# A change to a kernel

A Trainium2 kernel in Tile. Each change is traced through the code before it is run; then its result is given, and at the end why.

## The inputs

From the reference program:

~~~python
D_MODEL = 1024
BATCH = 1
SEQ = 1024
DEPTH = 1
CTX_LEN = 256
GRID_W = 64
D_MIX = 1024
HEAD_DIM = 64
N_Q_HEADS = 8
N_KV_HEADS = 2
Q_PER_KV = N_Q_HEADS // N_KV_HEADS
D_ATTN = N_Q_HEADS * HEAD_DIM
D_KV = N_KV_HEADS * HEAD_DIM
N_GM_GROUPS = 8
GM_GROUP_DIM = 64
D_GM = N_GM_GROUPS * GM_GROUP_DIM
CHUNK = 128
Q_BLOCK = 128
D_IN = D_ATTN + 2 * D_KV + 2 * D_GM
ROPE_THETA = 10000.0
N_EXPERTS = 16
CAPACITY_FACTOR = 2
EXPERT_FF = 2048
EPS = 1e-6
kernel_name = "hybrid_gqa_gmlp_ecmoe_dit_layer"
_drawn_inputs = setup_inputs
def setup_inputs(seed: int = 0) -> dict:
    key = jax.random.key(seed)
    ks = jax.random.split(key, 21)
    f32 = jnp.float32
    L = DEPTH
    def nrm(k, shape, s):
        return jax.random.normal(k, shape, f32) * s
    return {
        "x": nrm(ks[0], (BATCH, SEQ, D_MODEL), 1.0),
        "c": nrm(ks[1], (BATCH, D_MODEL), 1.0),
        "ctx": nrm(ks[2], (BATCH, CTX_LEN, D_MODEL), 1.0),
        "c_ctx": nrm(ks[3], (D_MODEL,), 1.0),
        "w_mod": nrm(ks[4], (L, D_MODEL, 6 * D_MODEL), D_MODEL ** -0.5),
        "b_mod": nrm(ks[5], (L, 6 * D_MODEL), 0.02),
        "g_mix": 1.0 + nrm(ks[6], (L, D_MODEL), 0.02),
        "g_ffn": 1.0 + nrm(ks[7], (L, D_MODEL), 0.02),
        "w_in": nrm(ks[8], (L, D_MODEL, D_IN), D_MODEL ** -0.5),
        "q_gain": 1.0 + nrm(ks[9], (L, HEAD_DIM), 0.02),
        "k_gain": 1.0 + nrm(ks[10], (L, HEAD_DIM), 0.02),
        "v_gain": 1.0 + nrm(ks[11], (L, D_GM), 0.02),
        "w_s": nrm(ks[12], (L, N_GM_GROUPS, CHUNK, CHUNK), CHUNK ** -0.5),
        "b_s": 1.0 + nrm(ks[13], (L, N_GM_GROUPS, CHUNK), 0.02),
        "w_out": nrm(ks[14], (L, D_MIX, D_MODEL), D_MIX ** -0.5),
        "w_router": nrm(ks[15], (L, D_MODEL, N_EXPERTS), D_MODEL ** -0.5),
        "w1": nrm(ks[16], (L, N_EXPERTS, D_MODEL, EXPERT_FF), D_MODEL ** -0.5),
        "w3": nrm(ks[17], (L, N_EXPERTS, D_MODEL, EXPERT_FF), D_MODEL ** -0.5),
        "w2": nrm(ks[18], (L, N_EXPERTS, EXPERT_FF, D_MODEL), EXPERT_FF ** -0.5),
        "g_final": 1.0 + nrm(ks[19], (D_MODEL,), 0.02),
    }
def setup_inputs(seed=0):
    import zlib
    import numpy as np
    out = dict(_drawn_inputs(seed))
    spreads = {}
    factors = {'ctx': 4.481,
     'g_mix': 2.947,
     'g_ffn': 2.778,
     'q_gain': 8.0,
     'k_gain': 8.0,
     'v_gain': 4.111,
     'b_s': 3.405,
     'g_final': 2.832}
    for name, (base, spread) in spreads.items():
        noise = np.random.default_rng([zlib.crc32(name.encode()), seed]).standard_normal(out[name].shape)
        drawn = base * np.exp(spread * noise) if base else spread * noise
        out[name] = __import__('jax').numpy.asarray(drawn.astype(out[name].dtype))
    for name, factor in factors.items():
        out[name] = (out[name] * factor).astype(out[name].dtype)
    return out
~~~

## The kernel

This version passes the check below. Parts that the changes do not touch are left out, as marked.

~~~python
from contextlib import ExitStack
from itertools import chain, cycle
import concourse.bass as bass
import concourse.tile as tile
from concourse import mybir
from concourse._compat import with_exitstack
F32 = mybir.dt.float32
F32R = mybir.dt.float32r
BF = mybir.dt.bfloat16
I32 = mybir.dt.int32
AF = mybir.ActivationFunctionType
OP = mybir.AluOpType
AX = mybir.AxisListType
PSUM = bass.MemoryType.PSUM
P = 128
D = 1024
# ... lines 17 to 20 left out
NK = NT + NC
DJ = D // P
HD = 64
NQ = 8
NKV = 2
QPK = NQ // NKV
# ... lines 27 to 37 left out
def layer(ctx: ExitStack, tc: tile.TileContext, a, out, dbg=None):
    nc = tc.nc
    dbg = dbg or {}
    def pool(name, bufs=1, side=None, **kw):
        return tc.alloc_tile_pool(name=name, bufs=bufs, side=side, reuse_waits="tile", **kw)
    acc = tc.dram_tile([S, D], F32, name="acc")
    xn2d = tc.dram_tile([S, D], F32, name="xn2d")
    consts = pool("consts")
    rawp = pool("rawp", 2, side="right")
    whl = pool("whl", 6, side="right")
    def w_pair():
        return [[whl.tile([P, 2, 512], F32R, name=n) for n in ("whi", "wlo")] for _ in range(2)]
    def w_part(pair, jj):
        return [w[:, jj % 2, :] for w in pair[jj // 2]]
    ident = consts.tile([P, P], F32, name="ident")
    nc.gpsimd.memset(ident, 1.0)
    nc.gpsimd.affine_select(out=ident, in_=ident, compare_op=OP.is_equal, fill=0.0, base=0,
                            pattern=[[-1, P]], channel_multiplier=1)
    sel4 = consts.tile([4, 2], F32, name="sel4")
    nc.vector.tensor_add(sel4, ident[:4, 0:2], ident[:4, 2:4])
# ... lines 58 to 67 left out
    csil = consts.tile([P, DJ, 2], F32, name="csil")
    c4 = consts.tile([P, DJ, 4], F32R, name="c4")
    modc = consts.tile([P, 16, 2], F32, name="modc")
    modl = consts.tile([P, 32], F32, name="modl")
    B1, B2 = modc[:, 0:8, :], modl[:, 8:16]
    G1 = consts.tile([P, DJ, 2], F32, name="G1")
    G2 = consts.tile([P, DJ], F32, name="G2")
    wr = consts.tile([P, DJ, NE], F32, name="wr")
# ... lines 76 to 82 left out
    HA = [mixp.tile([P, 2, DJ, P], F32R, name=f"H{i}") for i in range(2)]
    gms = pool("gms")
    def gm_tiles(dt):
        return [gms.tile([P, 2048], dt, name=f"gm{i}") for i in range(2)]
    kvp = pool("kvp")
    K1 = kvp.tile([P, NKV, NK * P], F32R, name="K1")
    V = kvp.tile([P, NK * NKV, HD], F32, name="V")
# ... lines 90 to 92 left out
    HL = [kvp.tile([P, 4, DJ, P], F32R, name="HL0")]
    def h1_tiles(dt):
        return [kvp.tile([P, 4, DJ, P], dt, name=n) for n in ("HL1", "HH1")]
    def h_part(w, t):
        return (HA[t // 2][:, t % 2] if t < 4 else HH1[:, t - 4]) if w == 0 else HL[t // 4][:, t % 4]
    psA = pool("psA", 1, space=PSUM)
    xs = pool("xs", 1, side="right")
    mS = tc.manual_schedule()
    mS.__enter__()
    vecs = xs.tile([NV, P], F32, name="vecs")
# ... lines 103 to 105 left out
    pv = psA.tile([P, 512], F32, name="tp", bufs=3)
    nc.tensor.transpose(pv[:, :16], vecs[:16], ident[:16, :16])
    nc.scalar.activation(csil.rearrange("p j i -> p i j"), pv[:, :16].rearrange("p (i j) -> p i j", i=2), AF.Silu)
    nc.vector.tensor_copy(c4[:, :, 0:2], csil)
    nc.vector.tensor_sub(c4[:, :, 2:4], csil, c4[:, :, 0:2].bitcast(F32))
    def split_to(hi, lo, src, eng=None):
        nc.scalar.copy(hi, src)
        (eng or nc.vector).tensor_tensor(lo, src, hi.bitcast(F32), op=OP.subtract)
    XS = {}
    gm4 = gm_tiles(F32)
    def x_load(kt):
        XS[kt] = gm4[kt // 2 - 2][:, kt % 2 * D:(kt % 2 + 1) * D] if 4 <= kt < 8 else xs.tile(
            [P, D], F32, name="x", bufs=4)
        nc.sync.dma_start(XS[kt], a["x"][kt * P:(kt + 1) * P, :] if kt < NT else
                          a["ctx"][(kt - NT) * P:(kt - NT + 1) * P, :])
    def x_prep(kt):
        x = XS[kt]
        jk = xs.tile([P, D], BF, name="jk")
        r = xs.tile([P, 1], F32, name="r", bufs=3)
        nc.scalar.activation(jk, x, AF.Square, accum_out=r)
        rsqrt_mean(r, r, D, 1)
        yield
        nc.vector.tensor_scalar(x, x, r, None, op0=OP.mult)
        yield
    def x_steps(kts):
        gs = [x_prep(kt) for kt in kts]
        next(gs[0])
        for g, g2 in zip(gs, gs[1:] + [iter(())]):
            next(g2, None)
# ... lines 135 to 183 stand in the diff
        w = w.rearrange("p t j c -> p (t j c)").rearrange("p (n a b) -> p n a b", n=2, a=4)
        wraw += [w[:, 0], w[:, 1]]
    wraw += [rawp.tile([P, 4, 512], F32, name="raw") for _ in range(2)]
    CB = (2, 3, 0, 1)
    def mod_load(n):
        nc.sync.dma_start(wraw[n], rows(a["w_mod"], n % 2 * 512, 512, CB[n // 2] * 512, 512))
    def mod_rows(n):
        jh = n % 2
        if jh == 0:
            XS["pr"] = psA.tile([P, 512], F32, name="pj", bufs=4)
        pr = XS["pr"]
        pair = w_pair()
        if n < 7:
            for h in range(2):
                split_to(*pair[h], wraw[n][:, h * 2:h * 2 + 2, :])
        for jj in range(4):
            j = jh * 4 + jj
            wh, wl = w_part(pair, jj)
            if n == 7:
                split_to(wh, wl, wraw[n][:, jj, :])
            nc.tensor.matmul(pr[:4, :], c4[:, j, :], wh, start=(j == 0), stop=False)
            nc.tensor.matmul(pr[:4, :], c4[:, j, :], wl, start=False, stop=(j == DJ - 1))
    def mod_columns(n, pr):
        mr = xs.tile([P, 512], F32, name="h", bufs=2)[:4]
        nc.vector.tensor_copy(mr, pr[:4, :])
        for b in range(4):
            nc.tensor.matmul(pm1[:, CB[n] * 4 + b, :], mr[:, b * P:(b + 1) * P], sel4, start=True, stop=True)
    for n in range(2):
        mod_load(n)
    for r0, nr, src in ((16, 8, "g_mix"), (24, 8, "g_ffn"), (32, 48, "b_mod"), (80, 8, "b_s"), (88, 8, "g_final")):
# ... lines 214 to 220 stand in the diff
        mod_rows(n)
        if n == 2:
            pv = psA.tile([P, 512], F32, name="tp", bufs=3)
            nc.tensor.transpose(pv[:, :NV], vecs, ident[:NV, :NV])
            nc.vector.tensor_copy(colv, pv[:, :NV])
            gmixc, gffnc, bmodc, bsc, gfc = (colv[:, i:j] for i, j in ((16, 24), (24, 32), (32, 80), (80, 88), (88, 96)))
        if n % 2 == 0 and n:
            mod_columns(n // 2 - 1, pr)
        pr = XS["pr"]
        if n == 3:
            rkv = wraw[2]
# ... lines 232 to 251 stand in the diff
    for jh in range(2):
        nc.sync.dma_start(wraw[jh], rows(a["w_in"], jh * 512, 512, c0, 512))
# ... lines 254 to 260 stand in the diff
    cosT, sinT = (pa.tile([P, NT, 32], F32, name=n) for n in ("cosT", "sinT"))
    qgb = pa.tile([P, 2, 32], F32, name="qgb")
    kgb = pa.tile([P, HD], F32, name="kgb")
    vgb = pa.tile([P, 512], F32, name="vgb")
    wsT = pa.tile([P, 8, P], F32, name="wsT")
    kraw = pa.tile([P, NK, NKV, HD], F32, name="kraw")
    for kt in (8, 9):
# ... lines 268 to 278 stand in the diff
    nc.sync.dma_start(sinT, a["sin_t"])
    nc.sync.dma_start(kgb, bcast(a["k_gain"], HD))
    nc.sync.dma_start(vgb, bcast(a["v_gain"], 512))
    wsr = pq_.tile([P, 8, P], F32, name="kr")
    nc.sync.dma_start(wsr, a["w_s"].rearrange("g i j -> i g j"))
    NS = 3 * NT
    C0 = (768 + 512, 768, 0)
    plan = {}
    def at(s, k, f, *args):
        plan.setdefault((s, k), []).append((f, args))
    wst = [wb, [None, None], [None, None]]
    wrest = rawp.tile([P, 4, 512], F32, name="raw")
    def w_load(n, jh, jj):
        r0 = jh * 512 + jj * P
        nc.sync.dma_start(wrest[:, jj, :], a["w_in"][r0:r0 + P, C0[n]:C0[n] + 512])
    def w_split(n, jh, jj):
        if jj == 0:
            wst[n][jh] = w_pair()
        split_to(*w_part(wst[n][jh], jj), wrest[:, jj, :], nc.vector if jh and jj % 2 == 0 else nc.gpsimd)
    for n in (1, 2):
        s0 = (n - 1) * NT
        for jj in range(4):
# ... lines 301 to 306 left out
    def g_load(n):
        if n < 64:
            cb, j = divmod(n, DJ)
            nc.sync.dma_start(wg[:, n % 4, :], a["w_mod"][j * P:(j + 1) * P, 2048 + cb * 512:2560 + cb * 512])
    def g_unit(n):
        cb, j = divmod(n, DJ)
        if n < 64:
            if j == 0:
                gs[cb] = pq_.tile([P, 512], F32, name="g", bufs=2)
                nc.scalar.activation(gs[cb], wg[:, n % 4, :], AF.Copy, scale=csil[:, 0, 0:1])
# ... lines 317 to 320 left out
        if j == 2 and cb:
            gs["pm"] = psA.tile([P, 512], F32, name="pk", bufs=1)
            for b_ in range(4):
                nc.tensor.matmul(gs["pm"][:, b_:b_ + 1], gs[cb - 1][:, b_ * P:(b_ + 1) * P], onec, start=True, stop=True)
        if j == 4 and cb:
            c = (cb - 1) * 4
            nc.vector.tensor_tensor(modl[:, c:c + 4], gs["pm"][:, :4], bmodc[:, 16 + c:20 + c], op=OP.add)
# ... lines 328 to 338 left out
    def k_norm(step):
        kv = kraw.rearrange("p t g d -> p (t g) d")
        if step == 0:
            ks["big"] = pq_.tile([P, NK, NKV, HD], F32, name="big")
            ks["ss"] = pq_.tile([P, NK * NKV], F32, name="kss")
            nc.scalar.activation(ks["big"], kraw, AF.Square)
        big, ss = ks["big"], ks["ss"]
        if step == 1:
            nc.vector.tensor_reduce(out=ss, in_=big.rearrange("p t g d -> p (t g) d"), axis=AX.X, op=OP.add)
            rsqrt_mean(ss, ss, HD, NK * NKV)
        if step == 2:
            nc.vector.tensor_tensor(kv, kv, ss.unsqueeze(2).to_broadcast([P, NK * NKV, HD]), op=OP.mult)
        if step == 3:
            nc.vector.tensor_tensor(kv, kv, kgb[:, None, :].to_broadcast([P, NK * NKV, HD]), op=OP.mult)
        if step == 4:
            ks["kr"] = pq_.tile([P, NT, NKV * 2, 32], F32, name="kr")
        tk = big.rearrange("p t g d -> p (t g d)")[:, :NT * 128].rearrange("p (t g s i) -> p t g s i", t=NT, g=NKV, s=2)
        xk = kraw[:, :NT].rearrange("p t g (s i) -> p t g s i", s=2)
        sb = sinT.unsqueeze(2).to_broadcast([P, NT, NKV, 32])
        if step == 4:
            nc.vector.tensor_tensor(ks["kr"], kraw[:, :NT].rearrange("p t g (s i) -> p t (g s) i", s=2),
                                    cosT.unsqueeze(2).to_broadcast([P, NT, NKV * 2, 32]), op=OP.mult)
# ... lines 361 to 367 left out
    def k_pair(t2, step):
        if step == 0:
            kd = ks["kd"] = pq_.tile([P, 2, NKV, 2, HD], F32, name="vp")
            for s_ in range(2):
                kt = t2 * 2 + s_
                src = ks["kr"][:, kt].rearrange("p (g s) i -> p g (s i)", g=NKV) if kt < NT else kraw[:, kt]
                nc.vector.tensor_copy(kd[:, s_], src.unsqueeze(2).to_broadcast([P, NKV, 2, HD]))
        if step == 1:
            pk = psA.tile([P, 512], F32, name="tp", bufs=3)
            ks["pk"] = pk.rearrange("p (g t) -> p g t", g=NKV)
            for s_ in range(2):
                for g in range(NKV):
                    nc.tensor.transpose(pk[:, (g * 2 + s_) * P:(g * 2 + s_ + 1) * P],
                                        ks["kd"][:, s_, g].rearrange("p a d -> p (a d)"), ident)
        kc = K1[:, :, t2 * 2 * P:(t2 + 1) * 2 * P]
        if step == 2:
            nc.scalar.copy(kc, ks["pk"])
# ... lines 385 to 391 left out
    def ws_transposed():
        for h in range(2):
            pw = psA.tile([P, 512], F32, name="tp", bufs=3)
            for g in range(4):
                nc.tensor.transpose(pw[:, g * P:(g + 1) * P], wsr[:, h * 4 + g, :], ident)
            nc.scalar.copy(wsT[:, h * 4:h * 4 + 4, :], pw.rearrange("p (g i) -> p g i", g=4))
    at(0, 7, ws_transposed)
    ps = {}
    vst = {}
    def v_norm(t):
        vg = vst[t] = pq_.tile([P, 512], F32, name="vv", bufs=2)
        nc.scalar.activation(vg, ps[t], AF.Gelu)
# ... lines 404 to 412 left out
    def v_mix(t, hf):
        pm = vst["pm", hf] = psA.tile([P, 512], F32, name="tp", bufs=3).rearrange("p (g s d) -> p g s d", g=4, s=2)
# ... lines 415 to 428 left out
    gmt = gm_tiles(F32)
    gmall = [gmt[t // 4][:, t % 4 * 512:(t % 4 + 1) * 512] for t in range(NT)]
    def u_gate(s):
        u = pq_.tile([P, 512], F32, name="vv", bufs=2)
        nc.scalar.activation(u, ps[s], AF.Gelu)
# ... lines 434 to 444 left out
    def q_norm(t):
        if t == 0:
            qst["tmp"] = pq_.tile([P, NK, NKV, HD], F32, name="big").rearrange("p t g d -> p (t g d)")
        sq = qst["tmp"][:, :512]
        nc.scalar.activation(sq, ps[2 * NT + t] if t < LATE else qst[t].rearrange("p h d -> p (h d)"), AF.Square)
# ... lines 450 to 452 left out
    def q_gain(t):
# ... lines 454 to 458 left out
        if 3 <= t:
            for h in range(NQ):
                nc.scalar.activation(qn[:, h], ps[2 * NT + t][:, h * HD:(h + 1) * HD], AF.Copy,
                                     scale=qst["ss", t][:, h:h + 1])
        else:
            nc.vector.tensor_tensor(qn, ps[2 * NT + t].rearrange("p (h d) -> p h d", h=NQ),
# ... lines 465 to 483 left out
    def q_keep(t):
        qst[t] = V[:, (t - LATE) * NQ:(t - LATE + 1) * NQ]
        nc.scalar.copy(qst[t].rearrange("p h d -> p (h d)"), ps[2 * NT + t])
# ... lines 487 to 505 left out
    hflat = [w.rearrange("p t j c -> p (t j c)") for w in (HL[0], HL[1], HH1)]
    K2 = hflat[0][:, :2560].rearrange("p (g k) -> p g k", g=NKV)
    QAB = [[hflat[0][:, 2560:3072], hflat[0][:, 3072:3584]], [hflat[0][:, 3584:], hflat[1][:, 3584:]]]
    VH, VL = (hflat[i][:, :(1 + 2 * NK * NKV) * HD] for i in (1, 2))
    def k_second(g):
        nc.scalar.copy(K2[:HD, g], K1[:HD, g])
# ... lines 512 to 519 left out
    def v_split():
        hi, lo = (w.rearrange("p (b d) -> p b d", d=HD)[:, 1::2, :] for w in (VH, VL))
        split_to(hi, lo, V)
# ... lines 523 to 530 left out
    def head(u, psum, tags):
        ptile = lambda k: psum.tile([P, 512], F32, name=tags[k][0], bufs=tags[k][1])
        t, g = divmod(u, NKV)
        QA, QB = QAB[0][u % 2], QAB[1][u % 2]
        st = {}
        def double():
            h0, n = (0, NQ) if u == 0 else (g * QPK, QPK)
            nc.scalar.copy(QD[:, h0:h0 + n], qall[t][:, h0 * HD:(h0 + n) * HD].rearrange("p (h d) -> p h d", h=n).unsqueeze(
                2).to_broadcast([P, n, 2, HD]))
        def turn(s):
            if s == 0:
                st["pq"] = ptile(0)
            nc.tensor.transpose(st["pq"][:, s * P:(s + 1) * P], QD[:, g * QPK + HORD[s]].rearrange("p a d -> p (a d)"),
                                ident)
        def high():
            (nc.vector.tensor_copy if u else nc.scalar.copy)(QA, st["pq"])
# ... lines 547 to 566 left out
        def spread(h):
            if h == 0:
                st["pm"] = ptile(0)
            nc.tensor.transpose(st["pm"][:, h * P:(h + 1) * P], st["m4"][:, h:h + 1].to_broadcast([P, P]), ident)
        def done():
            (nc.vector.tensor_copy if u else nc.scalar.copy)(QB[HD:], st["pm"][HD:])
            U[u] = (QA, QB)
        return dict(double=double, turn=turn, high=high, low=low, most=most, top=top, spread=spread, done=done)
    def in_order(f):
        f["double"]()
        yield
        for s in range(QPK):
            f["turn"](s)
# ... lines 580 to 592 left out
    h0 = in_order(head(0, psA, (("tp", 3), ("tp", 3))))
    def head0(n):
        for _ in range(n):
            next(h0, None)
# ... lines 597 to 599 left out
    for s in range(NS):
        n, t = divmod(s, NT)
        p = ps[s] = psA.tile([P, 512], F32, name="pj", bufs=4)
        hh, hl = h_part(0, t), h_part(1, t)
        for j in range(DJ):
            hi, lo = w_part(wst[n][j // 4], j % 4)
            nc.tensor.matmul(p, hh[:, j, :], hi, start=(j == 0), stop=False)
            nc.tensor.matmul(p, hh[:, j, :], lo, start=False, stop=False)
            nc.tensor.matmul(p, hl[:, j, :], hi, start=False, stop=(j == DJ - 1))
            for f, args in plan.pop((s, j), ()):
                f(*args)
    for sk in sorted(plan):
        for f, args in plan[sk]:
            f(*args)
    for _ in h0:
        pass
    pa.release()
    pq_.release()
    pb_ = pool("pb", 1)
    q_keep(NT - 1)
    mS.__exit__(None, None, None)
    psA.release()
# ... lines 622 to 627 stand in the diff
    def row_form(psum, dst, cols, hf, bufs=2):
        pb = psum.tile([P, 512], F32, name="tp", bufs=bufs)
        for jj in range(4):
            j = hf * 4 + jj
            nc.tensor.transpose(pb[:, jj * P:(jj + 1) * P], cols[:, j:j + 1].to_broadcast([P, P]), ident)
        nc.scalar.copy(dst[:, hf * 512:(hf + 1) * 512], pb)
    def gates(step):
        if step == 0:
            U["pr"] = psB.tile([P, 512], F32, name="po", bufs=2)
        for j in range(step * 4, step * 4 + 4):
            nc.tensor.matmul(U["pr"][:, :NE], B2[:, j:j + 1].to_broadcast([P, P]), wr[:, j, :], start=(j == 0),
                             stop=(j == DJ - 1))
        if step == 1:
            nc.vector.tensor_copy(brow, U["pr"][:, :NE])
            nc.vector.scalar_tensor_tensor(G2, modl[:, 16:24], 1.0, gffnc, op0=OP.add, op1=OP.mult)
            nc.vector.tensor_tensor(wr, wr, G2.unsqueeze(2).to_broadcast([P, DJ, NE]), op=OP.mult)
    def scores(u, kt):
        QA, QB = U[u]
        g = u % NKV
        pst = psB.tile([P, 512], F32, name="st", bufs=2)
        nc.tensor.matmul(pst, K1[:, g, kt * P:(kt + 1) * P], QA, start=True, stop=False)
        nc.tensor.matmul(pst, K2[:, g, kt * P:(kt + 1) * P], QB, start=False, stop=True)
        pf = pb_.tile([P, 512], F32, name="pf", bufs=4)
        nc.scalar.activation(pf, pst, AF.Exp, scale=HD ** -0.5)
        return pf
    def halves(pf):
        ph = pb_.tile([P, 512], F32R, name="ph", bufs=LAG)
        nc.scalar.copy(ph, pf)
        pl = pb_.tile([P, 512], F32R, name="pl", bufs=LAG)
        nc.gpsimd.tensor_tensor(pl, pf, ph.bitcast(F32), op=OP.subtract)
        return ph, pl
    def values(u, k, ph, pl, o):
        t, g = divmod(u, NKV)
        if k == 0 and o == 0:
            U["po", u] = psB.tile([P, 512], F32, name="po", bufs=2)
        b = (k * NKV + g) * 2 * HD
        blk = slice(b, b + 2 * HD) if o else slice(b + HD, b + 3 * HD)
        sl = slice(o * 256, (o + 1) * 256)
        for n, (st, mv) in enumerate(((VH, ph), (VL, ph), (VH, pl))):
            nc.tensor.matmul(U["po", u][:, sl], st[:, blk], mv[:, sl], start=(k == 0 and o == 0 and n == 0),
                             stop=(k == NK - 1 and n == 2), skip_group_check=True)
    def divide(u):
        t, g = divmod(u, NKV)
        po = U.pop(("po", u))
        del U[u]
        rec = pb_.tile([P, 256], F32, name="rec", bufs=1)
        nc.scalar.copy(rec[:HD], po[HD:, 0:256])
        nc.scalar.copy(rec[HD:], po[:HD, 256:512])
# ... lines 676 to 683 left out
    def w_out(cb, jh, later=None):
        raw = rawp.tile([P, 4, 512], F32, name="raw")
        nc.sync.dma_start(raw, rows(a["w_out"], jh * 512, 512, cb * 512, 512))
        if later is not None:
            later.append(raw)
            return
        pair = wob[cb][jh] = w_pair()
        for jj in range(4):
            hi, lo = w_part(pair, jj)
            nc.scalar.copy(hi, raw[:, jj, :])
            yield
            nc.vector.tensor_sub(lo, raw[:, jj, :], hi.bitcast(F32))
            yield
    wlast = []
    NU = NT * NKV
    LAG = 5
    parts = {}
    side = chain(w_out(0, 0), q_late(NT - 2), w_out(0, 1), q_late(NT - 1), w_out(1, 0), w_out(1, 1, wlast))
    CT, CP = {}, {"ps": psB}
    def c_load(t, step):
        if step == 0:
            CT["x", t] = CP["p"].tile([P, D], F32, name="xr", bufs=3)
            nc.sync.dma_start(CT["x", t], a["x"][t * P:(t + 1) * P, :])
        if step == 1:
            m = (raw5 if t else rawp).tile([P, 2, DJ, P], F32R, name="raw")
            mh, ml = CT["m", t] = m[:, 0], m[:, 1]
            split_to(mh[:, :4, :], ml[:, :4, :], qall[t].rearrange("p (j t) -> p j t", j=4), nc.gpsimd)
        if step == 2:
            CT["g"] = CP["ps"].tile([P, 512], F32, name="tp", bufs=2 if t else 1)
            for jj in range(4):
                nc.tensor.transpose(CT["g"][:, jj * P:(jj + 1) * P], gmall[t][:, jj * P:(jj + 1) * P], ident)
        mh, ml = CT["m", t] if step else (None, None)
        if step == 3:
            nc.scalar.copy(mh[:, 4:, :], CT["g"].rearrange("p (j t) -> p j t", j=4))
        if step == 4:
            nc.vector.tensor_sub(ml[:, 4:, :], CT["g"].rearrange("p (j t) -> p j t", j=4), mh[:, 4:, :].bitcast(F32))
    C_AT = 12
    HEAD = {(0, 0): (("turn", 0), ("turn", 1)), (0, 1): (("turn", 2), ("turn", 3), ("high",), ("low",)),
            (1, 1): (("most", 0),), (2, 0): (("most", 1),), (2, 1): (("most", 2),), (3, 0): (("most", 3),),
# ... lines 723 to 729 stand in the diff
        if (kt, half) == (6, 0) and u + 2 < NU:
            H[u + 2] = head(u + 2, psB, (("tp", 1), ("ap", 3)))
            H[u + 2]["double"]()
        if u and (kt, half) in SIDE:
# ... lines 734 to 739 stand in the diff
    H = {1: head(1, psB, (("tp", 1), ("ap", 3)))}
    for i in range(NU * NK + LAG):
        u, kt = divmod(i, NK)
        if fresh:
            parts[i - 1] = halves(fresh)
        fresh = scores(u, kt) if i < NU * NK else None
        place(u, kt, 0)
        next(fin, None)
        if i >= LAG:
            values(*divmod(i - LAG, NK), *parts[i - LAG], 0)
        place(u, kt, 1)
        if i >= LAG:
            v, k = divmod(i - LAG, NK)
            values(v, k, *parts.pop(i - LAG), 1)
            if k == NK - 1:
                fin = divide(v)
                next(fin)
        if i >= NU * NK - C_AT and (i - NU * NK + C_AT) % 2 == 0 and i < NU * NK - C_AT + 8:
            c_load(0, 1 + (i - NU * NK + C_AT) // 2)
    for _ in fin:
        pass
    for _ in side:
        pass
    for t in range(NT):
        dump(f"o{t}", qall[t])
    mB.__exit__(None, None, None)
# ... lines 766 to 772 stand in the diff
    rt = pool("rt", side="right")
    pe_ = pool("pe", 1, side="right")
    psC = pool("psC", 1, space=PSUM)
# ... lines 776 to 782 stand in the diff
                            pattern=[[1, P]], channel_multiplier=-1)
    ones_bf = pc_.tile([P, P], BF, name="ones_bf")
    nc.vector.memset(ones_bf, 1.0)
    slots = rt.tile([P, CAP], BF, name="slots")
    nc.gpsimd.iota(slots, pattern=[[1, CAP]], base=1, channel_multiplier=0, allow_small_or_imprecise_dtypes=True)
    info = rt.tile([P, NT, NE, 5], BF, name="info")
    pos = rt.tile([P, NT, NE], BF, name="pos")
    for t in range(NT):
        nc.vector.memset(info[:, t, :, 0:1], float(t))
    pio = pc_.tile([P, 1], F32, name="pio")
    nc.gpsimd.iota(pio, pattern=[[0, 1]], base=0, channel_multiplier=1, allow_small_or_imprecise_dtypes=True)
# ... lines 794 to 809 left out
    def sort_chunk(t, src):
# ... lines 811 to 818 left out
        for q in range(4):
            (nc.scalar.copy if q == 3 else nc.vector.tensor_copy)(x[:, q * 32:(q + 1) * 32], l[q * 32:q * 32 + NE, :])
# ... lines 821 to 843 left out
    def c_proj(t, k, j):
        j0, n = c_cuts(t)[k]
        if j == 0:
            CT["ps", k] = psC.tile([P, 512], F32, name="pj", bufs=3)
        ps, (mh, ml) = CT["ps", k][:, :n * P], CT["m", t]
        c0 = j0 % 4 * P
        hi, lo = (w[:, c0:c0 + n * P] for w in w_part(wob[j0 // 4][j // 4], j % 4))
        nc.tensor.matmul(ps, mh[:, j, :], hi, start=(j == 0), stop=False)
        nc.tensor.matmul(ps, mh[:, j, :], lo, start=False, stop=False)
        nc.tensor.matmul(ps, ml[:, j, :], hi, start=False, stop=(j == DJ - 1))
    def c_half(t, k):
# ... lines 855 to 858 left out
        y = CT["ps", k][:, :n * P]
        nc.vector.tensor_tensor(y, y, gt1b[:, j0 * P:(j0 + n) * P], op=OP.mult)
# ... lines 861 to 864 left out
    def c_mean(t, k):
        sq = CT["sq", t]
        if k == 0:
            nc.vector.tensor_scalar(sq[:, 0:1], sq[:, 0:1], 1.0, D * EPS, op0=OP.mult, op1=OP.add)
        else:
# ... lines 870 to 874 left out
            nc.vector.tensor_scalar(sq[:, 1:2], sq[:, k:k + 1], sq[:, 0:1], 1.0 / D, op0=OP.add, op1=OP.mult)
            nc.gpsimd.tensor_tensor(sq[:, 2:3], sq[:, 1:2], mhalf[:, :1], op=OP.pow)
    def c_norm(t):
        xr = CT["x", t]
        nc.sync.dma_start(acc[t * P:(t + 1) * P, :], xr)
        xn = pc_.tile([P, D], F32, name="xn", bufs=2)
        nc.scalar.mul(xn, xr, CT["sq", t][:, 2:3])
        nc.sync.dma_start(xn2d[t * P:(t + 1) * P, :], xn)
    def c_turn(t, k):
        CT["t"] = psC.tile([P, 512], F32, name="tp", bufs=2)
        j0, n = c_cuts(t)[k]
        for jj in range(n):
            nc.tensor.transpose(CT["t"][:, jj * P:(jj + 1) * P], CT["x", t][:, (j0 + jj) * P:(j0 + jj + 1) * P], ident)
    def c_copy(t, k):
        n = c_cuts(t)[k][1]
        CT["xT"] = pc_.tile([P, 4, P], F32, name="xT", bufs=2)
        nc.scalar.copy(CT["xT"][:, :n], CT["t"][:, :n * P].rearrange("p (j t) -> p j t", j=n))
    def c_logits(t, k):
        if k == 0:
            CT["pl", t] = psC.tile([P, 512], F32, name="pr", bufs=3)
        j0, n = c_cuts(t)[k]
        for jj in range(n):
            j = j0 + jj
            nc.tensor.matmul(CT["pl", t][:, :NE], CT["xT"][:, jj, :], wr[:, j, :], start=(j == 0), stop=(j == DJ - 1))
    def c_soft(t, step):
        if step == 0:
# ... lines 901 to 904 left out
            nc.scalar.activation(lg, lg, AF.Exp, bias=st[:, 0:1], accum_out=st[:, 1:2])
# ... lines 906 to 909 left out
        if step == 2:
            dst = pc_.tile([P, 32], F32, name="adl", bufs=2)
            nc.vector.transpose(dst, affs32[:, t:t + 2, :].rearrange("p t e -> p (t e)"))
            if t == NT - 1:
                CT["last"] = sort_chunk(t, dst)
            else:
                CT["run"] = chain(CT["run"], sort_chunk(t, dst))
    def c_sort(n):
        for _ in range(n):
            next(CT["run"], None)
    pools = {"raw1": rawp, "raw2": raw2, "raw4": raw4, "pe": pe_, "raw5": raw5, "gt": gtp, "mix": mixp, "gm": gms}
    r1, r2, r4, r5, r6 = (((f"raw{k}", "raw"),) for k in (1, 2, 4, 5, 6))
    m1, m2, m3, m4 = ((w,) for w in (("mix", "H0"), ("gm", "gm0"), ("mix", "H1"), ("gm", "gm1")))
    ONCE = {3: (("pe", "thl"), ("pe", "ye")), 12: (("gt", "gt2b"), ("pe", "xc")), 16: (("pd", "xa"),)}
# ... lines 924 to 926 left out
    NQT = NE * 4
    BLK, HALF = [], []
    for i in range(NQT + 1):
        if i < NQT:
            e, q = divmod(i, 4)
            for w in ("w1", "w3"):
                for jh in range(2):
                    HALF += [(len(BLK), hf, i, w, jh * 2 + hf) for hf in range(2)]
                    BLK.append(rows(a[w][e], jh * 512, 512, q * 512, 512))
        if i:
            e, q = divmod(i - 1, 4)
            if i == NQT - 1:
                ACC = len(BLK)
                BLK += [rows(acc, k * 256, 256, 0, D) for k in range(NT // 2)]
            for fh in range(2):
                HALF += [(len(BLK), hf, i, "w2", fh * 2 + hf) for hf in range(2)]
                BLK.append(rows(a["w2"][e], q * 512 + fh * 256, 256, 0, D))
    NB = len(BLK)
    raws, after = {}, {}
    PLACE = [ONCE.get(n) for n in range(len(BLK))]
    for n, pl in zip([n for n in range(len(BLK)) if n not in ONCE], chain(FIRST, cycle(TURN))):
        PLACE[n] = pl
    users = {}
    for n in range(len(BLK)):
# ... lines 951 to 953 left out
        us.append(n)
    after = {k: [n for p, n in after if p == k] for k, _ in after}
    LATER = 12
    after[None].remove(LATER)
    early, mid, behind = ([n for n in after[None] if any(p in ps for p, _ in PLACE[n])] for ps in (
        ("raw1", "raw2", "pe"), ("mix", "gm", "raw5", "raw4"), ("pd", "raw6")))
    def load(n, gate=None):
# ... lines 961 to 968 left out
        for k, tl in enumerate(tls):
            nc.sync.dma_start(flat(tl).rearrange("p (j c) -> p j c", j=m), BLK[n][:, k * m:(k + 1) * m, :])
        raws[n] = ts if len(ts) == 2 else [ts[0][:, hf * 2:hf * 2 + 2, :] for hf in range(2)]
    pairs, freed, held = {}, [], []
    LP = 1
    def split(m, eng=None):
        if m < len(HALF):
            n, hf = HALF[m][:2]
            pairs[m] = [whl.tile([P, 2, 512], F32R, name=nm) for nm in ("whi", "wlo")]
            if len(PRE) <= m < len(HALF) - LP:
                split_to(*pairs[m], raws[n][hf], eng)
            else:
                for j in range(2):
                    split_to(*(w[:, j, :] for w in pairs[m]), raws[n][hf][:, j, :], eng)
            if hf:
                del raws[n]
                for k in after.get(n, ()):
                    if m < len(PRE):
                        freed.append(k)
                    elif m <= 5:
                        behind.insert(0, k)
                    elif k == ACC:
                        held.append(k)
                    else:
                        load(k)
    CP["p"], CP["ps"] = pc_, psC
# ... lines 995 to 1018 stand in the diff
                at(t, sk, f, t, 1)
        if t + 1 < NT:
            for p_, step in ((0, 0), (3, 1), (11, 2), (12, 3), (13, 4)):
# ... lines 1022 to 1028 stand in the diff
    for n, sk in zip(mid, ((4, 8), (5, 8), (NT - 1, 0), (NT - 1, 0), (NT - 1, 0), (NT, 0), (NT, 1), (NT, 1))):
        at(*sk, load, n)
    for m, sk in enumerate(PRE):
        at(*sk, split, m, nc.gpsimd)
    at(NT, 3, lambda: load(freed.pop(0)))
    c_load(0, 0)
    for t in range(NT):
        for p_ in range(16):
            if p_ < DJ or t < NT - 1:
                c_proj(t, *divmod(p_, DJ))
            else:
                for j in (p_ * 2 % DJ, p_ * 2 % DJ + 1):
                    c_proj(t, p_ // 4 - 1, j)
            for f, args in plan.pop((t, p_), ()):
                f(*args)
    for p_ in range(16):
        for f, args in plan.pop((NT, p_), ()):
            f(*args)
        if p_ < 8:
            c_sort(TAIL[p_])
    for n, _ in enumerate(CT["last"]):
        if n >= CAP // 32:
            c_sort(1)
    c_sort(99)
    S3, F = TOP["x"], TOP["f"]
    def parts(dst3, src):
# ... lines 1055 to 1071 left out
    pth = psC.tile([P, 512], F32, name="pr", bufs=3)
    nc.tensor.transpose(pth[:, 0:NE], vstar.to_broadcast([NE, P]), ident[:NE, :NE])
# ... lines 1074 to 1077 left out
    pp_ = psC.tile([P, 512], F32, name="pr", bufs=3)
# ... lines 1079 to 1084 left out
    above = pc_.tile([P, 1, NE], BF, name="above")
# ... lines 1086 to 1088 left out
    pst = parts(info, affs)
    for _ in range(3):
        next(pst)
# ... lines 1092 to 1095 left out
    psC.release()
# ... lines 1097 to 1102 left out
    for nm, n in (("xa", 2 * D), ("xb", 2 * D), ("xe", D), ("s", 512), ("row", 2 + 2 * NT)):
# ... lines 1104 to 1108 left out
    def choose(e, step, hfs=(0, 1)):
        if step == 0:
            if 0 in hfs:
                CH["oh"] = rt.tile([P, NT, CAP], BF, name="oh", bufs=1)
            cs = slice(hfs[0] * 4, hfs[-1] * 4 + 4)
# ... lines 1114 to 1116 left out
        if step == 1:
            px = CH["px"] = psD.tile([P, 512], F32, name="tp", bufs=2)
            for c in range(NT):
                nc.tensor.matmul(px[:, :5], CH["oh"][:, c, :], info[:, c, e, :], start=(c == 0), stop=(c == NT - 1))
        if step == "rows":
            px = psD.tile([P, 512], F32, name="tp", bufs=2)
# ... lines 1123 to 1134 left out
    XE, G = {}, {}
    def gather(e):
        G["xe"] = pd.tile([P, D], F32, name="xe", bufs=1)
        nc.gpsimd.indirect_dma_start(out=G["xe"], out_offset=None, in_=xn2d,
                                     in_offset=bass.IndirectOffsetOnAxis(ap=idx[:, e:e + 1], axis=0))
    def x_turn(e, hf):
        if hf == 0:
            t = pd.tile([P, 2, DJ, P], F32R, name="xa" if e % 2 else "xb")
            XE[e] = t[:, 0], t[:, 1]
        G["pt", hf] = psD.tile([P, 512], F32, name="tp", bufs=2)
        for jj in range(4):
            nc.tensor.transpose(G["pt", hf][:, jj * P:(jj + 1) * P],
                                G["xe"][:, (hf * 4 + jj) * P:(hf * 4 + jj + 1) * P], ident)
    def x_scale(hf):
        G["xf", hf] = (rt.tile([P, 512], F32, name="oh") if hf else G["xe"][:, :512]).rearrange("p (j t) -> p j t", j=4)
        for jj in range(4):
            j, p = hf * 4 + jj, G["pt", hf][:, jj * P:(jj + 1) * P]
            if hf:
                nc.vector.tensor_scalar(G["xf", hf][:, jj, :], p, G2[:, j:j + 1], B2[:, j:j + 1], op0=OP.mult, op1=OP.add)
            else:
                nc.scalar.activation(G["xf", hf][:, jj, :], p, AF.Identity, scale=G2[:, j:j + 1], bias=B2[:, j:j + 1])
    def x_split(e, hf):
        hs = slice(hf * 4, hf * 4 + 4)
        split_to(XE[e][0][:, hs, :], XE[e][1][:, hs, :], G["xf", hf], X_ENG)
# ... lines 1159 to 1163 left out
    def h_turn(i):
        G["ph"] = psD.tile([P, 512], F32, name="tp", bufs=2)
        for k in range(4):
            nc.tensor.transpose(G["ph"][:, k * P:(k + 1) * P], G["s"][:, k * P:(k + 1) * P], ident)
    def h_high(i):
        t = pe_.tile([P, 2, 4, P], F32R, name="thl" if i < NQT - 1 else "ye")
        G["th", i], G["tl", i] = t[:, 0], t[:, 1]
        nc.scalar.copy(G["th", i], G["ph"].rearrange("p (j t) -> p j t", j=4))
    def h_low(i):
        nc.vector.tensor_sub(G["tl", i], G["ph"].rearrange("p (j t) -> p j t", j=4), G["th", i].bitcast(F32))
    def y_scale(e, cb):
        if cb == 0:
            G["ye"] = pe_.tile([P, D], F32, name="ye")
        sl = slice(cb * 512, (cb + 1) * 512)
        nc.vector.scalar_tensor_tensor(G["ye"][:, sl], PY[e][cb], gate[:, e:e + 1], G["gt2b"][:, sl], op0=OP.mult, op1=OP.mult)
# ... lines 1179 to 1181 left out
    def final_gain(hf):
        if hf == 0:
            G["gf"] = pd.tile([P, D], F32, name="xe", bufs=1)
            G["row"] = pd.tile([P, 2 + 2 * NT], F32, name="row")
        row_form(psD, G["gf"], gfc, hf)
    def last_gather():
        G["ar"] = pd.tile([P, D], F32, name="xb")
# ... lines 1189 to 1192 left out
    def z_square(t):
        r = G["row"][:, 2 + t:3 + t]
        jk = rt.tile([P, D], BF, name="oh", bufs=1)
        nc.scalar.activation(jk, z_chunk(t), AF.Square, scale=D ** -0.5, accum_out=r)
        nc.gpsimd.tensor_scalar(r, r, EPS, None, op0=OP.add)
        nc.gpsimd.tensor_tensor(r, r, mhalf[:, :1], op=OP.pow)
    def gain_psum():
        G["gfp"] = []
        for hf in range(2):
            G["gfp"].append(psD.tile([P, 512], F32, name="tp", bufs=2))
            nc.scalar.copy(G["gfp"][hf], G["gf"][:, hf * 512:(hf + 1) * 512])
    def z_late(t):
        z, r = z_chunk(t), G["row"][:, 2 + t:3 + t]
        if t % 2:
            if t == 7:
                nc.vector.tensor_scalar(r, r, 1.0, None, op0=OP.mult)
            nc.scalar.activation(z, z, AF.Copy, scale=r)
            nc.gpsimd.tensor_tensor(z, z, G["gf"], op=OP.mult)
        else:
            for hf in range(2):
                sl = slice(hf * 512, (hf + 1) * 512)
                nc.vector.scalar_tensor_tensor(z[:, sl], z[:, sl], r, G["gfp"][hf], op0=OP.mult, op1=OP.mult)
# ... lines 1215 to 1218 left out
    def g_row(hf):
        if hf == 0:
            G["gt2b"] = gtp.tile([P, D], F32, name="gt2b")
# ... lines 1222 to 1225 left out
    H_STEPS = {0: (9, 13, 13, 14), 1: (9, 11, 12, 14), NQT - 2: (9, 13, 14, 15), NQT - 1: (7, 8, 9, 9)}
    CHOOSE = (1, 6, 7)
    G_ROW = ((3, 9), (3, 11))
    for hf in range(2):
# ... lines 1230 to 1239 left out
    for i in range(NQT):
        at(i, 5 if i < NQT - 1 else 3, silu, i)
        steps = H_STEPS.get(i, H_STEPS[1])
        steps = [divmod(i * 12 + k, 12) if i < NQT - 1 else (i, k) for k in steps]
# ... lines 1244 to 1260 left out
        pw = psD.tile([P, 512], F32, name="tp", bufs=2)
        for _ in range(n):
            nc.tensor.matmul(pw, XE["w"][:, 0, :P], XE["w"][:, 0, :], start=True, stop=True)
    XE["w"] = pairs[0][0]
    for hf in range(2):
# ... lines 1266 to 1269 left out
    for _ in pst:
# ... lines 1271 to 1281 left out
    for b in range(4):
        nm, n = (("tp", 2), ("tp", 2), ("py0", 1), ("py1", 1))[b]
        pts.append(psD.tile([P, 512], F32, name=nm, bufs=n))
# ... lines 1285 to 1288 left out
    def first_high(b):
        for j in (2 * b, 2 * b + 1):
            nc.scalar.activation(XE[0][0][:, j, :], pts[b][:, j % 2 * P:(j % 2 + 1) * P], AF.Identity,
                                 scale=G2[:, j:j + 1], bias=B2[:, j:j + 1])
# ... lines 1293 to 1309 left out
    last = {}
    for h, (n, hf, i, w, part) in enumerate(HALF):
# ... lines 1312 to 1324 left out
        if w == "w2":
# ... lines 1326 to 1328 left out
            hi, lo = (x.rearrange("p a b -> p (a b)") for x in pr)
            th, tl = (G[n, i - 1][:, part, :] for n in ("th", "tl"))
            fst, lst = q == 0 and part == 0, q == 3 and part == 3
            for cb in range(2):
                sl = slice(cb * 512, (cb + 1) * 512)
# ... lines 1334 to 1353 left out
    def y_last(cb):
        sl = slice(cb * 512, (cb + 1) * 512)
        py, ar = PY[NE - 1][cb], G["ar"][:, sl]
        nc.vector.scalar_tensor_tensor(py, py, gate[:, NE - 1:], G["gt2b"][:, sl], op0=OP.mult, op1=OP.mult)
# ... lines 1358 to 1363 left out
    for cb in range(2):
        sl = slice(cb * 512, (cb + 1) * 512)
        for part in range(4):
            hi, lo = (x.rearrange("p a b -> p (a b)") for x in last[part])
# ... lines 1368 to 1413 left out
~~~

## The check

Each version is built for the chip and then run in the instruction-level simulator with its race detector on. The run must end, and the outputs must be finite and agree with the reference within bounds. A version can fail by a data race, a semaphore race, a deadlock, NaN or inf, wrong values, a read of memory that it has not written, or a refusal by the build. The simulator fills memory that was never written with NaN and refuses most reads of bytes that still belong to an earlier tile. Tile gives a tile its slot at its first write; tiles of one tag take their slots in the order in which the code first writes them, while other ready work may be reordered; a deadlock over slots is found when the kernel is built. The race detector takes semaphore waits and drains, with what follows from them, as order. Queue order serves between TensorE's matmuls and transposes, except in the row-tile case below; on another engine it does not order a compute instruction's write after an earlier compute instruction's read, whatever the distance. It also counts as data races, when nothing orders them, two engines on one PSUM bank and 32-partition quadrant, reads included; two matmuls from different row tiles of one tiling mode into one bank and quadrant; and two Pool instructions in which different Q7 cores both read or both write the same 16 partitions, the cores being counted from each operand's start partition. A wait on an engine's compute instruction covers its earlier compute instructions. Most reads of SBUF or PSUM bytes last written under another tensor's name are refused, padding included.

## Change 1, to the kernel above

~~~diff
--- before.py
+++ after.py
@@ -135,49 +135,55 @@
             yield
             next(g)
             yield
-    LOW_P = ((2, 4, 6), (), ())
-    def modulate(g, n, j):
-        i = 1 if g == 2 else 0
-        pt = psA.tile([P, 512], F32, name="tp", bufs=3)[:, :n * P]
-        for t in range(n):
-            nc.tensor.transpose(pt[:, t * P:(t + 1) * P], XS[g * 4 + t][:, j * P:(j + 1) * P], ident)
-        h = xs.tile([P, 512], F32, name="h", bufs=2)[:, :n * P]
-        pv, hv = (w.rearrange("p (t c) -> p t c", t=n) for w in (pt, h))
-        parts = [(slice(0, 2), HA[0]), (slice(2, 4), HA[1])] if g == 0 else [(slice(0, n), HH1 if g == 1 else HHC[0])]
-        nc.scalar.activation(h, pt, AF.Identity, scale=G1[:, j, i:i + 1], bias=B1[:, j, i:i + 1])
-        for t, hi in parts:
-            nc.vector.tensor_copy(hi[:, :, j, :], hv[:, t])
-        for t, hi in parts:
-            (nc.gpsimd if j in LOW_P[g] else nc.vector).tensor_tensor(HL[g][:, t, j, :], hv[:, t], hi[:, :, j, :].bitcast(F32),
-                                                                      op=OP.subtract)
-    def kv_group(g, side, steps):
-        n = 2 if g == 2 else 4
-        ps = [psA.tile([P, 512], F32, name="pj", bufs=4) for _ in range(n)]
+    GROUPS = ((0,), (1, 2), (3, 4))
+    def h_pair(q, j):
+        if q == 4:
+            return XS["ctx"][:, j % 4, 0], XS["ctx"][:, j % 4, 1]
+        if q < 2:
+            return HA[q][:, :, j, :], HL[0][:, q * 2:q * 2 + 2, j, :]
+        return HH1[:, q * 2 - 4:q * 2 - 2, j, :], HL[1][:, q * 2 - 4:q * 2 - 2, j, :]
+    def turn(g, j):
+        pt = XS["pt", g, j] = psA.tile([P, 512], F32, name="tp", bufs=3)
+        for i, kt in enumerate(2 * q + t for q in GROUPS[g] for t in range(2)):
+            nc.tensor.transpose(pt[:, i * P:(i + 1) * P], XS[kt][:, j * P:(j + 1) * P], ident)
+    def modulate(g, j):
+        if ("pt", g, j) not in XS:
+            turn(g, j)
+        n = len(GROUPS[g]) * 2 * P
+        pt = XS.pop(("pt", g, j))
+        h = xs.tile([P, 512], F32, name="h", bufs=2)
+        for i, sl in ((0, slice(0, 2 * P)), (1, slice(2 * P, n))) if g == 2 else ((0, slice(0, n)),):
+            nc.scalar.activation(h[:, sl], pt[:, sl], AF.Identity, scale=G1[:, j, i:i + 1], bias=B1[:, j, i:i + 1])
+        hv = h.rearrange("p (q t c) -> p q t c", q=2, t=2)
+        for k, q in enumerate(GROUPS[g]):
+            nc.vector.tensor_copy(h_pair(q, j)[0], hv[:, k])
+        for k, q in enumerate(GROUPS[g]):
+            hi, lo = h_pair(q, j)
+            nc.vector.tensor_tensor(lo, hv[:, k], hi.bitcast(F32), op=OP.subtract)
+    def kv_group(g, side):
+        kts = [2 * q + t for q in GROUPS[g] for t in range(2)]
+        ps = [psA.tile([P, 512], F32, name="pj", bufs=4) for _ in kts]
         if g == 0:
-            modulate(g, n, 0)
-            modulate(g, n, 1)
+            modulate(g, 0)
+            modulate(g, 1)
             split_to(*wkv2, rkv[:, 2:4, :])
         for j in range(DJ):
             if j + 2 < DJ:
-                modulate(g, n, j + 2)
+                modulate(g, j + 2)
             elif g < 2:
                 if g == 1 and j + 2 == DJ:
-                    gmc = [w.rearrange("p (t j c) -> p t j c", t=2, j=DJ) for w in gm_tiles(F32R)]
-                    HHC.append(gmc[0])
-                    HL.append(gmc[1])
-                modulate(g + 1, 4 if g == 0 else 2, j + 2 - DJ)
-            for t in range(n):
-                hh = (HHC[0][:, t] if g == 2 else h_part(0, g * 4 + t))[:, j, :]
-                hl = HL[g][:, t, j, :]
-                nc.tensor.matmul(ps[t][:, :256], hh, wkv[j // 4][0][:, j % 4, :], start=(j == 0), stop=False)
-                nc.tensor.matmul(ps[t][:, :256], hh, wkv[j // 4][1][:, j % 4, :], start=False, stop=False)
-                nc.tensor.matmul(ps[t][:, :256], hl, wkv[j // 4][0][:, j % 4, :], start=False, stop=(j == DJ - 1))
-            for _ in range(steps[j]):
+                    XS["ctx"] = gms.tile([P, 2048], F32R, name="gm0").rearrange("p (s w t c) -> p s w t c", s=4, w=2, t=2)
+                modulate(g + 1, j + 2 - DJ)
+            for i, kt in enumerate(kts):
+                hh, hl = (w[:, kt % 2, :] for w in h_pair(kt // 2, j))
+                nc.tensor.matmul(ps[i][:, :256], hh, wkv[j // 4][0][:, j % 4, :], start=(j == 0), stop=False)
+                nc.tensor.matmul(ps[i][:, :256], hh, wkv[j // 4][1][:, j % 4, :], start=False, stop=False)
+                nc.tensor.matmul(ps[i][:, :256], hl, wkv[j // 4][0][:, j % 4, :], start=False, stop=(j == DJ - 1))
+            for _ in range(2 if g == 0 and j < 2 else 1):
                 next(side, None)
-        for t in range(n):
-            kt = g * 4 + t
-            nc.scalar.copy(kraw[:, kt], ps[t][:, :128].rearrange("p (g d) -> p g d", g=NKV))
-            nc.scalar.copy(V[:, kt * NKV:(kt + 1) * NKV], ps[t][:, 128:256].rearrange("p (g d) -> p g d", g=NKV))
+        for i, kt in enumerate(kts):
+            nc.scalar.copy(kraw[:, kt], ps[i][:, :128].rearrange("p (g d) -> p g d", g=NKV))
+            nc.scalar.copy(V[:, kt * NKV:(kt + 1) * NKV], ps[i][:, 128:256].rearrange("p (g d) -> p g d", g=NKV))
     pm1 = psA.tile([P, 512], F32, name="pk", bufs=1)[:, :32].rearrange("p (b i) -> p b i", i=2)
     wraw = [rawp.tile([P, 4, 512], F32, name="raw") for _ in range(2)]
     for w in h1_tiles(F32):
@@ -214,7 +220,7 @@
         nc.sync.dma_start(vecs[r0:r0 + nr], a[src].rearrange("(r p) -> r p", p=P))
     for n in range(2, 8):
         mod_load(n)
-    for kt in range(4):
+    for kt in range(2):
         x_load(kt)
     pr = None
     for n in range(8):
@@ -232,20 +238,21 @@
             for h in range(2):
                 nc.sync.dma_start(rkv[:, h * 2:h * 2 + 2, :].rearrange("p a b -> p (a b)").rearrange(
                     "p (j c) -> p j c", j=4), rows(a["w_in"], h * 512, 512, 512, 256))
-            for kt in range(4, 8):
+            for kt in range(2, 8):
                 x_load(kt)
     wkv = w_pair()
-    xst = x_steps(range(4))
+    xst = x_steps((0, 1))
+    next(xst)
     next(xst)
     mod_columns(3, pr)
-    for _ in range(2):
-        next(xst)
+    for _ in xst:
+        pass
+    for j in range(3):
+        turn(0, j)
+    split_to(*wkv[0], rkv[:, 0:2, :])
     nc.vector.tensor_tensor(modc, pm1, bmodc[:, :16].unsqueeze(2).to_broadcast([P, 16, 2]), op=OP.add)
     nc.vector.scalar_tensor_tensor(G1, modc[:, 8:16, :], 1.0, gmixc.unsqueeze(2).to_broadcast([P, DJ, 2]),
                                    op0=OP.add, op1=OP.mult)
-    for _ in xst:
-        pass
-    split_to(*wkv[0], rkv[:, 0:2, :])
     c0 = 768 + 512
     wraw = [rawp.tile([P, 4, 512], F32, name="raw") for _ in range(2)]
     wb = [w_pair() for _ in range(2)]
@@ -254,7 +261,7 @@
     def w_steps():
         for jh in range(2):
             for jj in range(4):
-                split_to(*w_part(wb[jh], jj), wraw[jh][:, jj, :], nc.gpsimd)
+                split_to(*w_part(wb[jh], jj), wraw[jh][:, jj, :])
                 yield
     wkv2 = wkv[1]
     wkv = [[w.rearrange("p a b -> p (a b)").rearrange("p (j c) -> p j c", j=4) for w in h] for h in wkv]
@@ -268,11 +275,9 @@
         x_load(kt)
     hl1, HH1 = h1_tiles(F32R)
     HL.append(hl1)
-    HHC = []
-    kv_group(0, x_steps(range(4, 8)), (1, 1, 2, 2, 2, 1, 1, 1))
-    ws = chain(x_steps((8, 9)), w_steps())
-    kv_group(1, ws, (1,) * 8)
-    kv_group(2, ws, (1,) * 8)
+    ws = chain(x_steps(range(2, 6)), x_steps(range(6, 10)), w_steps())
+    for g in range(3):
+        kv_group(g, ws)
     xs.release()
     pq_ = pool("pq", 1, side="right")
     nc.sync.dma_start(cosT, a["cos_t"])
@@ -622,6 +627,8 @@
     def dump(name, tl):
         if name in dbg:
             nc.gpsimd.dma_start(dbg[name], tl)
+    gtp = pool("gtp", side="right")
+    gt1b = gtp.tile([P, D], F32, name="gt2b")
     psB = pool("psB", 1, space=PSUM)
     mB = tc.manual_schedule()
     mB.__enter__()
@@ -723,7 +730,7 @@
             (3, 1): (("most", 4),), (4, 0): (("most", 5),), (5, 1): (("most", 6),), (6, 1): (("most", 7),),
             (7, 0): (("most", 8),), (7, 1): (("most", 9), ("top",)),
             (9, 0): (("spread", 0), ("spread", 1), ("spread", 2), ("spread", 3), ("done",))}
-    SIDE = ((0, 0), (4, 1), (8, 1))
+    SIDE = ((1, 0), (3, 1), (9, 1))
     GATES = ((1, 0), (2, 0))
     fresh, fin, nxt = None, iter(()), None
     def place(u, kt, half):
@@ -734,6 +741,8 @@
             next(side, None)
         if u == 0 and (kt, half) in GATES:
             gates(GATES.index((kt, half)))
+        if u == NU - 1 and half == 0 and kt in (6, 8):
+            row_form(psB, gt1b, modl[:, 0:8], kt // 8, 1)
         if u + 1 < NU:
             for name, *args in HEAD.get((kt, half), ()):
                 H[u + 1][name](*args)
@@ -766,7 +775,6 @@
     psB.release()
     pb_.release()
     kvp.release()
-    gtp = pool("gtp", side="right")
     raw2 = pool("raw2", 3, side="right")
     raw4 = pool("raw4", 2, side="right")
     raw5 = pool("raw5", 2)
@@ -776,7 +784,6 @@
     pc_ = pool("pc", 1, side="right")
     w4 = [raw4.tile([P, 4, 512], F32R, name="raw") for _ in range(2)]
     wob[1][1] = [[w[:, h * 2:h * 2 + 2, :] for w in w4] for h in range(2)]
-    gt1b = gtp.tile([P, D], F32, name="gt2b")
     upper = pc_.tile([P, P], BF, name="upper")
     nc.gpsimd.memset(upper, 1.0)
     nc.gpsimd.affine_select(out=upper, in_=upper, compare_op=OP.is_gt, fill=0.0, base=0,
@@ -995,24 +1002,23 @@
     mC = tc.manual_schedule()
     mC.__enter__()
     CT["run"] = iter(())
-    SORTS = (2, 2, 2, 2, 2, 1, 1, 1, 2, 2, 2, 2, 2, 2, 2, 1)
+    SORTS = (2, 2, 2, 2, 2, 1, 1, 1, 1, 2, 2, 2, 2, 2, 2, 1)
+    SORTS_LAST = SORTS[:9] + (1, 1, 1, 1, 1, 0, 0)
     PRE = ((7, 9), (7, 10))
     MEAN, NORM = (2, 1), (2, 6)
     TAIL = (2, 1, 1, 0, 0, 1, 1, 1)
     plan = {}
-    for hf in range(2):
-        at(0, 2 + 2 * hf, row_form, psC, gt1b, modl[:, 0:8], hf)
     for jj in range(4):
         at(0, 2 * jj + 1, lambda jj: split_to(*w_part(wob[1][1], jj), wlast[0][:, jj, :]), jj)
     for t in range(NT):
         last = t == NT - 1
         cuts = len(c_cuts(t)) - 1
         for sk, f, *args in (
-                ((t, 7), c_half, t, 0), ((t, 9), c_turn, t, 0), ((t, 10), c_copy, t, 0), ((t, 10), c_mean, t, 0),
-                ((t, 12), c_logits, t, 0), ((t, 15), c_half, t, cuts), ((t + 1, 1), c_turn, t, cuts),
-                ((t + 1, 2), c_copy, t, cuts), ((t + 1, MEAN[last]), c_mean, t, cuts), ((t + 1, NORM[last]), c_norm, t),
-                ((t + 1, 4), c_logits, t, cuts), ((t + 1, 5), c_soft, t, 0), ((t + 1, 6), c_soft, t, 1),
-                ((t + 1, 7), c_soft, t, 2)):
+                ((t, 7), c_half, t, 0), ((t, 10), c_turn, t, 0), ((t, 11), c_copy, t, 0), ((t, 11), c_mean, t, 0),
+                ((t, 13), c_logits, t, 0), ((t, 15), c_half, t, cuts), ((t + 1, 2), c_turn, t, cuts),
+                ((t + 1, 3), c_copy, t, cuts), ((t + 1, MEAN[last]), c_mean, t, cuts), ((t + 1, NORM[last]), c_norm, t),
+                ((t + 1, 5), c_logits, t, cuts), ((t + 1, 6), c_soft, t, 0), ((t + 1, 7), c_soft, t, 1),
+                ((t + 1, 8), c_soft, t, 2)):
             at(*sk, f, *args)
         if last:
             for sk, f in ((11, c_half), (13, c_turn), (14, c_copy), (14, c_mean), (15, c_logits)):
@@ -1022,7 +1028,7 @@
                 at(t, p_, c_load, t + 1, step)
         if t:
             for p_ in range(16):
-                at(t, p_, c_sort, SORTS[p_])
+                at(t, p_, c_sort, (SORTS_LAST if last else SORTS)[p_])
         if t < len(early):
             at(t, 0, load, early[t])
     at(NT, 4, load, LATER)
~~~

### Trace

1. Hunks in order.
 - 135: groups become (0,), (1,2), (3,4) in tile pairs. New `h_pair`, `turn`, `modulate`; context h goes to a ring in tag `gm0`; all subtractions move to Vector.
 - 214/232: x0, x1 load early; x2..x7 load in the `n == 3` block. `turn(0, 0..2)` and the `wkv[0]` split move ahead of `G1`.
 - 254/268: `w_split` of `wb` on Vector; `ws` chains two `x_steps` and `w_steps`.
 - 622/766/776: `gtp` and `gt1b` move before `psB`.
 - 723/734: `SIDE` moves; `row_form(psB, gt1b, ...)` runs in the last unit with tag `tp`, bufs 1.
 - 995/1022: the c_* steps move one slot later; `SORTS` is 27 in sum, `SORTS_LAST` less.

2. Is every x normalised before its transpose? `x_steps` yields twice per tile, and tile index i is scaled at call 2(i+1). For x0, x1 two `next` calls and the drain finish both before `turn(0, j)`. Group 0 makes 2+2+1·6 = 10 calls. `modulate(1, 0)` is emitted at j=6, before that trip's call, so after 2+2+4 = 8 calls; tiles 2..5 need exactly 8. `modulate(2, 0)` comes at group 1, j=6, after 10+6 = 16 calls; tiles 6..9 need 16. Both counts meet exactly.

3. Does `w_steps` finish? 8+8+8 = 24 yields against 10+8+8 = 26 calls. The last `wb` split is call 24, group 2, j=5, ahead of the projections. First writes of `whi`/`wlo` run `wkv[0]`, `wkv2`, `wb`, which is also the creation order; two and four pairs fill six slots.

4. Shapes. `h_pair(q, j)` gives [P,2,128] for `HA[q]`, for `HL[0][:, 0:2]` or `2:4`, and for `HH1`/`HL[1]` at 0:2 or 2:4. Later `h_part` reads `HA[t // 2][:, t % 2]`, `HH1[:, t - 4]`, `HL[t // 4][:, t % 4]`: the same places. In group 0, h and pt are written and read over 256 columns only. In group 2, columns 0:256 take i=0 (x6, x7) and 256:512 take i=1 (context), as the modulation needs. No unwritten column is touched.

5. Does the context ring overwrite live data? `gm0` first holds x4, x5, last read by `turn(1, 7)` at group 1, j=5. The new `gm0` is first written by `modulate(2, 0)` at j=6, so the old tile has no later reader. The size is 4·2·2·128 = 2048. Trip j reads slot j % 4 while j+2 is written; slot (j+2) % 4 was last read at trip j-2, in one tile whose dependencies are tracked. x6, x7 stay in `gm1`, which gets no new tile until `gmt`.

6. x slots: x0, x1, x2, x3, then x8, x9 in the slots of x0, x1. The sync DMA of x8 waits for `turn(0, 7)` at group 0, j=5. That turn needs only earlier DMAs, and x8 is first read at call 11, in group 1. No circle.

7. PSUM in that phase: three early `turn` tiles fill `tp`; `modulate(0, 3)` needs the first back, whose reader (`nc.scalar.activation` in `modulate(0, 0)`) is emitted before. `pj`: four `pr` tiles, two, four, four; each reuse follows the copies of `kraw` and `V` or `mod_columns`. `HL1`/`HH1` are first rewritten at group 0, j=6, after the `wkv2` split has read `rkv`.

8. Does `gtp` fit in attention? It adds 4 KiB on the right, above `rawp` (16 KiB) and `whl` (48 KiB); `pq_` and `xs` are gone. The visible sum is about 16+48+16+16+63+29+2+4 = 194 KiB against about 208 KiB in the Trainium skill's SBUF page. Some tiles are left out, so the total cannot be formed; nothing printed shows an overflow. The release order of the right stack is unchanged.

9. `row_form` in the last unit: u=15, kt 6 and 8 (i=156, 158), hf = kt // 8 = 0 and 1. Tag `tp` has one slot. `c_load(0, 2)` takes it at i=150 and reads it last at i=154, before i=156; no head is created for u=16. Banks: st 2 + po 2 + tp 1 + ap 3 = 8. `modl[:, 0:8]` was complete in the previous phase. The ACT copy of half 0 frees the slot for half 1. The first reader is `c_half`, in the next phase.

10. `SIDE`: calls before the head of t=6 (u=10, kt 6) are 27+2 = 29 before and now; for t=7, 35 and 35. So the `q_late` deadlines hold. At i=148 the count is 41 where it was 42, since (9,1) falls after `c_load(0, 1)`. At worst that swaps the first writes of m and the last raw in `rawp`; both fit its two slots, the older raw draining by itself.

11. Routing steps. `c_turn` 10, `c_copy` 11, `c_logits` 13; next tile's 2, 3, 5; soft 6, 7, 8. `CT["t"]` and `CT["xT"]` are always consumed before reassignment; in the last tile `c_logits(7, 0)` at 13 precedes `c_copy(7, 1)` at 14. `c_mean` at (t+1,2) is listed before `c_norm` at the same slot. `c_soft(7, 2)` at (8,8) runs, since that loop covers 16, and `CT["last"]` is set before its use. `pj` 3 + `tp` 2 + `pr` 3 = 8 banks.

12. Could the thinner sort schedule break an order? Between softs there are 27 calls where there were 28; after `c_soft(6, 2)` only 6, then 7 from `TAIL`. Chunks stay sequential through `chain`. Leftovers run by `c_sort(1)` beside `CT["last"]` once n >= 4, then `c_sort(99)`. If the last chunk combined with `TOP` before chunk 6 had updated it, values would be wrong. The body of `sort_chunk` is left out, so this stays open; the printed tail loop plainly expects a remainder.

13. Weighing. No printed line yields a certain fault. The riskiest new access is the context ring in `gm0`, closed by `modulate(1, 7)` being emitted at j=5 ahead of the new tile's first write at j=6. The residual risks are the unseen sort order (wrong values) and the unseen space total. A pass is forecast.

Verdict before the run: it passes the check (chance of passing: 73 in 100).

### Result

The version passed the check. It also gave the right result on a Trainium2 chip.

## Why change 1 passed

A near version deadlocked:

~~~text
DeadlockException: Deadlock detected!
Tile tp_5386 (needed by I-5387, InstMatmult from kernel.py::639) is waiting for a slot of tag 'tp' (without tag= or offset=, a tile's tag is its name) of pool 'psB' (bufs=1); all of that tag's slots are held by tp_5357.
If the tiles on a line above must be live at the same time, raise bufs= for their tag or give some of them another tag.
  line 1416, in kernel: with tile.TileContext(nc) as tc:
~~~

From that version to this one:

~~~diff
--- before.py
+++ after.py
@@ -742,6 +742,6 @@
         if u == 0 and (kt, half) in GATES:
             gates(GATES.index((kt, half)))
-        if u == NU - 1 and half == 0 and kt in (2, 4):
-            row_form(psB, gt1b, modl[:, 0:8], kt // 4, 1)
+        if u == NU - 1 and half == 0 and kt in (6, 8):
+            row_form(psB, gt1b, modl[:, 0:8], kt // 8, 1)
         if u + 1 < NU:
             for name, *args in HEAD.get((kt, half), ()):
~~~

The easiest place to break is the new `row_form(psB, gt1b, modl[:, 0:8], kt // 8, 1)` in the last unit. Its tag `tp` in `psB` has one slot, and `c_load(0, step)` uses the same slot.

With `NU * NK` = 160 and `C_AT` = 12, steps 1 to 4 run at the ends of i = 148, 150, 152 and 154. Step 2 writes `CT["g"]`; steps 3 and 4 still read it. The unit u = 15 has i = 150 + kt. `kt in (6, 8)` therefore puts the two halves at i = 156 and 158, after the last reader. Head 15's last `tp` tile is read by `done` at i = 149, and no head 16 exists.

The near version used `kt in (2, 4)`, so its first half came at i = 152, in `place(u, kt, 0)`, ahead of step 3 at that trip's end. Its transpose needed the slot while two reads of `CT["g"]` were still to come. The message names tag `tp`, `psB`, bufs=1 and an `InstMatmult`; it does not name the code behind the holder `tp_5357`, which is likely `CT["g"]`.

The deciding rule is in the message and the code's order: tiles live together on a one-slot tag cannot both be placed. The near version got no program.

The trace in hindsight. The forecast was right. Step 9 decided it: "reads it last at i=154, before i=156" recounts correctly, and the near version's deadlock confirms that this order matters. Two phrases in step 1 are false. "`w_split` of `wb` on Vector": the altered `split_to` stands in `w_steps`. "the c_* steps move one slot later": both listed `c_half` at 7 and 15 and the second-cut `c_mean` and `c_norm` keep their slots. Step 13 ranked the `gm0` ring riskiest, although the demonstrated hazard was the `tp` slot of step 9. Step 8's total, step 10's `q_late` deadlines and step 12's sort order rested on left-out lines; the pass settles the space doubt, and shows no wrong values from the other two.

To carry over. When a helper that takes a tile of a one-slot PSUM tag is moved into a manually scheduled loop, compute the trip of every other first write and last read on that tag, including calls at the end of the same trip, and place the helper after the last read.
